# A change to a kernel

A Trainium2 kernel in raw Bass. Each change is traced through the code before it is run; then its result is given, and at the end why.

## The inputs

From the reference program:

~~~python
D_MODEL = 2048
BATCH = 1
SEQ = 256
DEPTH = 1
PLE_DIM = 256
EPS = 1e-6
N_HEADS_MLA = 16
Q_LORA = 512
KV_LORA = 512
QK_NOPE = 128
QK_ROPE = 64
V_DIM = 128
QK_DIM = QK_NOPE + QK_ROPE
ROPE_THETA = 10000.0
Q_BLOCK = 128
SSM_EXPAND = 2
D_INNER = SSM_EXPAND * D_MODEL
SSM_HEADDIM = 64
N_HEADS_SSM = D_INNER // SSM_HEADDIM
SSM_GROUPS = 8
HEADS_PER_GROUP = N_HEADS_SSM // SSM_GROUPS
D_STATE = 128
CONV_WIDTH = 4
CHUNK = 256
CONV_DIM = D_INNER + 2 * SSM_GROUPS * D_STATE
D_FF = ((8 * D_MODEL // 3 + 255) // 256) * 256
IN_SPLITS = (Q_LORA, KV_LORA, QK_ROPE, D_INNER, CONV_DIM, N_HEADS_SSM, D_MODEL, D_MODEL)
D_IN_PROJ = Q_LORA + KV_LORA + QK_ROPE + D_INNER + CONV_DIM + N_HEADS_SSM + 2 * D_MODEL
kernel_name = "hybrid_mla_ssd_gated_block"
~~~

The reference program's inputs, by name, type and shape:

~~~text
x: float32 [1, 256, 2048]
p: float32 [1, 1, 256, 256]
positions: int32 [1, 256]
mix_norm_pre: float32 [1, 2048]
mix_norm_post: float32 [1, 2048]
w_in: float32 [1, 2048, 15488]
q_norm: float32 [1, 512]
w_uq: float32 [1, 512, 3072]
kv_norm: float32 [1, 512]
w_ukv: float32 [1, 512, 4096]
conv_w: float32 [1, 4, 6144]
conv_b: float32 [1, 6144]
dt_bias: float32 [1, 64]
a_log: float32 [1, 64]
d_skip: float32 [1, 64]
ssm_norm: float32 [1, 4096]
w_attn_o: float32 [1, 2048, 2048]
w_ssm_o: float32 [1, 4096, 2048]
w_out: float32 [1, 2048, 2048]
ffn_norm_pre: float32 [1, 2048]
ffn_norm_post: float32 [1, 2048]
w_gate: float32 [1, 2048, 5632]
w_up: float32 [1, 2048, 5632]
w_down: float32 [1, 5632, 2048]
ple_norm_pre: float32 [1, 2048]
ple_norm_post: float32 [1, 2048]
w_ple_gate: float32 [1, 2048, 2048]
w_ple: float32 [1, 256, 2048]
~~~

## The kernel

This version passes the check below. Parts that the changes do not touch are left out, as marked.

~~~python
from contextlib import ExitStack
import numpy as np
import concourse.bass as bass
from concourse import mybir
F32 = mybir.dt.float32
F32R = mybir.dt.float32r
I32 = mybir.dt.int32
ALU = mybir.AluOpType
ACT = mybir.ActivationFunctionType
D_MODEL, SEQ, PLE_DIM, EPS = 2048, 256, 256, 1e-6
HEADS, Q_LORA, KV_LORA, NOPE, ROPE, VDIM = 16, 512, 512, 128, 64, 128
QK = NOPE + ROPE
# ... lines 13 to 28 left out
P = 128
KT = D_MODEL // P
NEG = -1.0e30
RING = 4
CHUNK = 1024
# ... lines 34 to 51 left out
V_MIXPRE, V_MIXPOST, V_FFPRE, V_FFPOST, V_PLPRE, V_PLPOST, V_QN, V_KVN = 0, 16, 32, 48, 64, 80, 96, 100
# ... lines 53 to 58 left out
def build(nc, x, p_in, positions, mix_norm_pre, mix_norm_post, w_in, q_norm, w_uq, kv_norm, w_ukv,
# ... lines 60 to 62 left out
    V, S, T = nc.vector, nc.scalar, nc.tensor
# ... lines 64 to 68 left out
    U0 = LO0 + RING * CHUNK * 4
# ... lines 70 to 75 left out
        at = [start]
# ... lines 77 to 85 left out
    ident, tri, ones, tri_ones = cst[:, 0:128], cst[:, 128:256], cst[:, 256:384], cst[:, 128:384]
# ... lines 87 to 95 left out
    kr, r_q, r_kv = keep[:, 0, :], keep[:, 1, :], keep[:, 2, :]
# ... lines 97 to 99 left out
    ssq = const("ssq", [P, 3, 2, 4])
    hss = const("hss", [P, 2, 2, 4])
    st = const("st", [P, 5, 4, 2])
    def at(name, shape, offset, dt=F32):
        return nc.alloc_sbuf_tensor_at(name, list(shape), dt, offset=offset)
# ... lines 105 to 139 left out
    sg = gated("sg", [P, 2, 512])
    prod = gated("prod", [P, 2, 512])
# ... lines 142 to 150 left out
    qp = attn("qp", [P, SEQ])
# ... lines 152 to 155 left out
    sc = attn("sc", [P, 2, 384])
    pt = attn("pt", [P, 2, 384])
    mx, nm, ls, rl = (attn(n, [P, 2, 2]) for n in ("mx", "nm", "ls", "rl"))
# ... lines 159 to 165 stand in the diff
    ux = at("ux", [P, 2, SEQ], T0 + 6144)
    p_tok = at("p_tok", [P, 2, PLE_DIM], U0 + 12 * 2048)
    pc = at("pc", [P, 2, 2, SEQ], U0 + 14 * 2048, F32R)
    ee = at("ee", [P, 2, D_MODEL], G0)
    ga = at("ga", [P, 2, 512], G0 + 8 * 2048)
    wpc = at("wpc", [P, D_MODEL], G0 + 12 * 2048)
    psum = nc.alloc_psum_tensor("acc", [P, 8, 512], F32)
# ... lines 173 to 178 stand in the diff
    CREDIT = {"sg_so": 1, "so_ev": 1, "sg_ao": 1, "ao_ev": 1, "ffg_ev": 1, "ffu_ev": 1, "ssm_lo": 1}
    ACCQ = (0, 1, 3, 4, 6)
    names = {}
    def sem(name):
        if name not in names:
            names[name] = nc.alloc_semaphore(name)
        return names[name]
# ... lines 186 to 197 left out
    def rope_dt(phase, it, c):
        return phase == "ssm" and isinstance(it, int) and it == 0 and c in RD_AT
    def first_x(it, c):
        return isinstance(it, int) and it == 0 and c in X_AT
    def source(phase, it, c):
        ds = bass.ds
        if phase in TURNS and isinstance(it, int):
# ... lines 205 to 264 left out
    def _(sp):
# ... lines 266 to 285 left out
        for phase, (per, its) in PHASES.items():
            if phase == "bc":
                continue
            def load(it, c):
# ... lines 290 to 297 left out
                for src in parts:
                    sp.dma_start(dst[:, :, o:o + src.shape[2]], src).then_inc(raw_in[slot], 16)
# ... lines 300 to 316 left out
    def _(pool):
# ... lines 318 to 331 left out
        pool.wait_ge(sem("ssm_lo"), GROUPS + CREDIT["ssm_lo"])
        pool.dma_start(pos_i[:, :], positions.partition_broadcast(P)).then_inc(sem("pos_in"), 16)
        pool.dma_start(rope_c[:, :], rope_in).then_inc(sem("rope_in"), 16)
        pool.wait_ge(sem("chunk_done"), BASE["wo"])
        for b in range(2):
            pool.dma_start(h[:, b, :], x.rearrange("(b p) d -> b p d", p=P)[b]).then_inc(sem("h_in"), 16)
        pool.dma_start(wp[:, :], mix_norm_post.partition_broadcast(P)).then_inc(sem("wp_in"), 16)
        pool.wait_ge(sem("chunk_done"), BASE["dn"])
        pool.dma_start(p_tok[:, :, :], p_in.rearrange("(b p) d -> p b d", p=P)).then_inc(sem("p_in"), 16)
        pool.dma_start(wp[:, :], ffn_norm_post.partition_broadcast(P)).then_inc(sem("wp_in"), 16)
        pool.wait_ge(sem("chunk_done"), BASE["pl"])
        pool.dma_start(wpc[:, :], ple_norm_post.partition_broadcast(P)).then_inc(sem("wpc_in"), 16)
    @block.tensor
    def _(pe):
        for name, n in CREDIT.items():
            pe.sem_inc(sem(name), n)
        def mm3(o, wh, wl, xh, xl, start, stop):
            T.matmul(o, wh, xh, start=start, stop=False, skip_group_check=True)
            T.matmul(o, wh, xl, start=False, stop=False, skip_group_check=True)
            return T.matmul(o, wl, xh, start=False, stop=stop, skip_group_check=True)
# ... lines 352 to 357 left out
        def chunk(phase, it, c, banks, src, kts, start, stop, cols=256):
            begin(phase, it, c)
            wh, wl = ring(c, cols)
# ... lines 361 to 371 left out
            last.then_inc(sem("chunk_done"), 1)
        def group(phase, it, c0, banks, src, k0=0, n=4, after=None):
# ... lines 374 to 386 left out
        for _ in range(14):
# ... lines 388 to 390 left out
        T.transpose(bank(7)[:, 0:16], rows[0:16, 0, :], cst[0:16, 0:16]).then_inc(sem("pv_mm"), 1)
# ... lines 392 to 400 left out
        for c_ in range(4):
# ... lines 402 to 409 left out
        def rope_dt_chunk(c_):
            begin("ssm", 0, c_)
            wh, wl = ring(c_, 128)
# ... lines 413 to 416 left out
            last.then_inc(sem("chunk_done"), 1)
# ... lines 418 to 423 left out
        def cum_sums():
# ... lines 425 to 427 left out
            T.matmul(bank(6)[:, 64:128], tri, da[:, 1, :], start=False, stop=True).then_inc(sem("cum_mm"), 1)
            T.matmul(bank(7)[0:64, 0:SEQ], da[:, 0, :], tri_ones, start=True, stop=False)
            T.matmul(bank(7)[0:64, P:SEQ], da[:, 1, :], tri, start=False, stop=True).then_inc(sem("cum_mm"), 1)
        def ssd_step(it, c_):
# ... lines 432 to 459 left out
            if c_ == 14:
                pe.wait_ge(sem("sq_sum"), it * 2)
                T.matmul(bank(7)[:, 0:256], ones, sq[:, 0, :], start=True, stop=True).then_inc(sem("ss_mm"), 1)
# ... lines 463 to 492 left out
        for c_ in range(16):
# ... lines 494 to 503 left out
        def by_tokens(phase, it, c, banks, src, k0, start, stop):
            begin(phase, it, c)
            wh, wl = ring(c, 512)
            for j in range(2):
                for blk, b in enumerate(banks):
                    t = slice(blk * P, blk * P + P)
                    x_hi, x_lo = src[:, k0 + j, 0, t], src[:, k0 + j, 1, t]
                    T.matmul(bank(b), x_hi, wh[:, j, :], start=start and j == 0, stop=False, skip_group_check=True)
                    T.matmul(bank(b), x_hi, wl[:, j, :], start=False, stop=False, skip_group_check=True)
                    last = T.matmul(bank(b), x_lo, wh[:, j, :], start=False, stop=stop and j == 1,
                                    skip_group_check=True)
            last.then_inc(sem("chunk_done"), 1)
# ... lines 516 to 521 left out
        def so_iter(it):
            head = isinstance(it, int)
            pe.wait_ge(sem("sg_so"), it + CREDIT["sg_so"])
# ... lines 525 to 528 left out
            pe.wait_ge(sem("so_ev"), it + CREDIT["so_ev"])
            for c_ in range(8, 24):
                if head and c_ == 8:
                    pe.wait_ge(sem("ssm_lo"), GROUPS - 1 + CREDIT["ssm_lo"])
                if head and c_ == 22:
                    pe.wait_ge(sem("ssm_lo"), GROUPS + CREDIT["ssm_lo"])
# ... lines 535 to 540 left out
        T.matmul(bank(4)[:, SEQ:2 * SEQ], dupk, kr[0:64, :], start=True, stop=True).then_inc(sem("krot_mm"), 1)
        pe.wait_ge(sem("rkv_ready"), 1)
        for blk in range(2):
# ... lines 544 to 547 left out
        def attn_rot(it):
            pe.wait_ge(sem("qp_ev"), it)
# ... lines 550 to 553 left out
            T.matmul(bank(6)[:, 0:SEQ], rotm, qp[:, :], start=True, stop=True).then_inc(sem("rot_mm"), 1)
        def attn_scores(it):
            pe.wait_ge(sem("kn_ev"), it)
# ... lines 557 to 561 left out
            for hd in range(2):
                for q, o, n in ((0, 0, 128), (1, 128, 256)):
                    t = slice(q * P, q * P + P)
                    T.matmul(bank(4 + hd)[:, o:o + n], qn[:, hd, t], kn[:, hd, 0:n], start=True, stop=False)
                    last = T.matmul(bank(4 + hd)[:, o:o + n], qr[:, hd, t], kpe[:, 0:n], start=False, stop=True)
                last.then_inc(sem("scores_mm"), 1)
        def attn_turn(it):
            for hd in range(2):
                pe.wait_ge(sem("pn"), it * 2 - 1 + hd)
                if hd == 1:
                    if isinstance(it, int) and it == 1:
# ... lines 573 to 575 left out
                for j in range(3):
                    last = T.transpose(bank(6 + hd)[:, j * P:j * P + P], sc[:, hd, j * P:j * P + P], ident)
                last.then_inc(sem("pt_mm"), 1)
        def attn_values(it):
            pe.wait_ge(sem("pt_ev"), it * 2)
            pe.wait_ge(sem("v_ev"), it)
            for hd in range(2):
                T.matmul(bank(7)[:, hd * SEQ:hd * SEQ + SEQ], vt[:, 0, hd, :], pt[:, hd, 0:256], start=hd == 0,
                         stop=False, skip_group_check=True)
                last = T.matmul(bank(7)[:, hd * SEQ + P:hd * SEQ + SEQ], vt[:, 1, hd, :], pt[:, hd, 256:384],
                                start=False, stop=hd == 1, skip_group_check=True)
            last.then_inc(sem("av_mm"), 1)
        def attn_main(it, c_):
            begin("at", it, c_)
            if c_ < 2:
# ... lines 591 to 597 stand in the diff
                wh, wl = ((w[:, c_ % RING, 0:768].rearrange("p (t n) -> p t n", n=2 * QK)) for w in (whi, wlo))
                for j in range(2):
                    kt = 2 * c_ + j
                    st, sp_ = kt == 0, kt == 3
                    x2 = (c[:, kt, 0, :], c[:, kt, 1, :])
                    for hd in range(2):
                        o = slice(hd * NOPE, hd * NOPE + NOPE)
# ... lines 605 to 613 stand in the diff
                    for hd in range(2):
                        o = slice(hd * NOPE, hd * NOPE + NOPE)
                        last = mm3(bank(3)[:, hd * SEQ:hd * SEQ + SEQ], wh[:, j, o], wl[:, j, o],
                                   c[:, 4 + j, 0, :], c[:, 4 + j, 1, :], j == 0 and hd == 0, j == 3 and hd == 1)
            else:
                if not (isinstance(it, int) and it == 0):
                    pe.wait_ge(sem("v_ev"), it)
                wh, wl = ring(c_, 256)
                for j in range(4):
                    for blk in range(2):
                        o, t = bank(1)[:, blk * SEQ:blk * SEQ + SEQ], slice(blk * P, blk * P + P)
                        for n_, (a_, w_) in enumerate(((0, wh), (0, wl), (1, wh))):
                            last = T.matmul(o, c[:, 4 + j, a_, t], w_[:, j, :],
                                            start=j == 0 and blk == 0 and n_ == 0,
                                            stop=j == 3 and n_ == 2 and blk == 1, skip_group_check=True)
            last.then_inc(sem("chunk_done"), 1)
        def attn_iter(it):
            attn_main(it, 0)
            if not (isinstance(it, int) and it == 1):
# ... lines 633 to 639 left out
        for c_ in range(4):
# ... lines 641 to 644 left out
        PAIR = ((0, 1), (2, 3))
        def mixed_turned(n):
# ... lines 647 to 649 left out
            for j in range(4):
                for blk in range(2):
                    o = j % 2 * SEQ + blk * P
                    last = T.transpose(bank(4 + j // 2)[:, o:o + P], prod[:, blk, j * P:j * P + P], ident)
            last.then_inc(sem("mt_mm"), 1)
        def ao_iter(it):
            if it == 0:
# ... lines 657 to 666 stand in the diff
                    attn_turn(8)
                if it and c_ == 3:
                    mixed_turned(it - 1)
# ... lines 670 to 679 stand in the diff
            ao_iter(it)
        for it in range(4):
            if it == 0:
                pe.wait_ge(sem("sg_ao"), 4 + CREDIT["sg_ao"])
            if it == 1:
                pe.wait_ge(sem("ao_ev"), 4 + CREDIT["ao_ev"])
            if it > 1:
                pe.wait_ge(sem("wo_ev"), 2 * it - 2)
                pe.wait_ge(sem("wo_sq"), 2 * it - 2)
# ... lines 689 to 695 stand in the diff
            pe.wait_ge(sem("h_new"), 8 * step + 2 * q + 2)
            if q >= 2:
                pe.wait_ge(sem("u_lo"), KT * (step + 1) + 4 * q - 4)
            b = H_BANKS[step][q % 2]
            for j in range(4):
                for blk in range(2):
                    kt = 4 * q + j
# ... lines 703 to 708 stand in the diff
            k, q = divmod(c_, 2)
# ... lines 710 to 716 stand in the diff
                for blk in range(2):
                    last = T.matmul(bank(6)[:, blk * P:blk * P + P], ones, dgr[:, blk, :], start=True, stop=True)
                last.then_inc(sem("r_row_mm"), 1)
        def ff_iter(it):
            if not isinstance(it, int):
                pe.wait_ge(sem("ffg_ev"), it + CREDIT["ffg_ev"])
            group("ff", it, 0, (4, 5) if isinstance(it, int) else (0, 1), u)
            pe.wait_ge(sem("ffu_ev"), it + CREDIT["ffu_ev"])
# ... lines 725 to 728 left out
        for n in range(4):
            for k in range(22):
                if n == 0 and k == 0:
                    pe.wait_ge(sem("ffg_ev"), 22 + CREDIT["ffg_ev"])
# ... lines 733 to 735 left out
                if n == 1 and k == 0:
                    pe.wait_ge(sem("ffu_ev"), 22 + CREDIT["ffu_ev"])
                if n > 1 and k == 0:
                    pe.wait_ge(sem("dn_ev"), 2 * n - 2)
                    pe.wait_ge(sem("dn_sq"), 2 * n - 2)
                if n == 1 and k == 2:
                    pe.wait_ge(sem("p_in"), 16)
                    for i in range(2):
                        for blk in range(2):
                            last = T.transpose(bank(4)[:, i * SEQ + blk * P:i * SEQ + blk * P + P],
                                               p_tok[:, blk, i * P:i * P + P], ident)
                    last.then_inc(sem("pt8_mm"), 1)
                by_tokens("dn", n // 2, n % 2 * 22 + k, PAIR[n % 2], g, 2 * k, k == 0, k == 21)
        def ple(c_):
            if c_ == 0:
                pe.wait_ge(sem("pc_lo"), 1)
                pe.wait_ge(sem("dn_ev"), 6)
# ... lines 753 to 755 left out
            by_tokens("pl", 0, c_, ((0, 1), (4, 5))[c_ % 2], pc, 0, True, True)
        def gate(n, c_):
# ... lines 758 to 763 left out
            by_tokens("pg", n, c_, ((0, 1), (4, 5))[n % 2], u, 2 * c_, c_ == 0, c_ == 7)
        ple(0)
        ple(1)
        h_turned(1, 0)
# ... lines 768 to 777 stand in the diff
    @block.scalar
    def _(act):
        S.preload_act_table_set("natural_log_exp_and_others")
# ... lines 781 to 786 left out
                act.wait_ge(sem("chunk_done"), num(phase, it, c) - RING + 1)
            S.activation(whi[:, slot, 0:w], raw[:, slot, 0:w], ACT.Copy).then_inc(sem("hi_ready"), 1)
        def group_end(phase, it, c_last):
            act.wait_ge(sem("chunk_done"), num(phase, it, c_last) + 1)
        def rstd(src, tmp, name, n):
            act.wait_ge(sem(name + "_ms"), n)
            S.activation(tmp, src, ACT.Ln).then_inc(sem(name + "_ln"), 1)
            act.wait_ge(sem(name + "_ln"), n)
            S.activation(tmp, tmp, ACT.Exp, scale=-0.5).then_inc(sem(name + "_r0"), 1)
        def x_square(b):
# ... lines 797 to 799 left out
            S.activation(sq_tok[:, 0:1024], x_tok[:, b, 0:1024], ACT.Square, accum_out=st0[:, b, 0:1]) \
# ... lines 801 to 806 left out
        for b in range(8):
            act.wait_ge(sem("xt_mm"), b + 1)
            for k in range(2):
                kt = 2 * b + k
                S.activation(u[:, kt, 0, :], bank(b)[:, k * SEQ:k * SEQ + SEQ], ACT.Identity,
                                 scale=pv[:, V_MIXPRE + kt:V_MIXPRE + kt + 1]).then_inc(sem("u_hi"), 1)
            if b in (0, 2, 4, 6):
                split("bc", 0, b // 2)
        def conv_first(it, tiles, banks):
            for t, b in zip(tiles, banks):
                S.activation(xs[:, t, :], bank(b)[:, 0:SEQ], ACT.Identity,
                                 scale=gp_main[:, 18 + t:19 + t], bias=gp_main[:, 24 + t:25 + t]) \
# ... lines 819 to 836 left out
        def ssm_side(it, c_):
            if c_ == 2:
                group_end("ssm", it - 1, 19)
                act.wait_ge(sem("ssm_lo"), it - 1 + CREDIT["ssm_lo"])
                S.activation(z[:, :, :], psum[:, 0:4, 0:SEQ], ACT.Silu).then_inc(sem("z_act"), 1)
# ... lines 842 to 846 left out
            if c_ == 14:
                act.wait_ge(sem("yz"), it * 4)
                S.activation(sq[:, :, :], z[:, :, :], ACT.Square).then_inc(sem("sq_ready"), 1)
            if c_ == 18:
# ... lines 851 to 853 left out
                S.activation(rs[:, 1, :], rs[:, 1, :], ACT.Exp, scale=-0.5).then_inc(sem("r0"), 1)
                act.wait_ge(sem("yn"), it * 4)
                S.activation(g[:, bass.ds(it * 4 - 4, 4), 0, :], z[:, :, :], ACT.Copy).then_inc(sem("ssm_hi"), 1)
        for c_ in range(20):
# ... lines 858 to 861 left out
            if c_ == 12:
# ... lines 863 to 867 left out
                S.activation(d_e[:, :, :], d_e[:, :, :], ACT.Exp, scale=-1.0).then_inc(sem("dt_exp"), 1)
# ... lines 869 to 877 left out
        def split_c(q):
# ... lines 879 to 887 left out
            S.activation(sqc, psum[:, b:b + 2, 0:SEQ], ACT.Square).then_inc(sem("c_sq"), 1)
        for c_ in range(20):
# ... lines 890 to 893 left out
        def so_gate(it):
            group_end("so", it, 7)
            act.wait_ge(sem("so_ev"), it + CREDIT["so_ev"])
            S.activation(sg[:, :, :], psum[:, 0:2, :], ACT.Sigmoid).then_inc(sem("sg_so"), 1)
        for c_ in range(4, 24):
            split("so", 0, c_)
            if c_ == 5:
# ... lines 901 to 903 left out
                for k, r in ((0, r_q), (1, r_kv)):
                    act.wait_ge(sem("qkv_ln"), k + 1)
                    S.activation(r, r, ACT.Exp, scale=-0.5).then_inc(sem("qkv_r0"), 1)
            if c_ == 10:
                act.wait_ge(sem("ssm_lo"), GROUPS + CREDIT["ssm_lo"])
# ... lines 909 to 918 left out
        def attn_side(it, c_):
            later = not (isinstance(it, int) and it == 1)
            if c_ == 0 and later:
                for hd in range(2):
                    act.wait_ge(sem("pt_mm"), it * 2 - 3 + hd)
                    if hd == 0 and not (isinstance(it, int) and it == 2):
# ... lines 925 to 930 left out
            if c_ == 3 and not (isinstance(it, int) and it > 8):
                for hd in range(2):
                    for q, o, n in ((0, 0, 128), (1, 128, 256)):
                        act.wait_ge(sem("smax"), it * 2 - 1 + hd)
                        S.activation(sc[:, hd, o:o + n], sc[:, hd, o:o + n], ACT.Exp,
                                     bias=nm[:, hd, q:q + 1], scale=SCALE,
                                     accum_out=ls[:, hd, q:q + 1]).then_inc(sem("pexp"), 1)
        for c_ in range(4):
            split("at", 0, c_)
        for c_ in range(4):
# ... lines 941 to 943 left out
            for c_ in range(4):
                split("at", it, c_)
                attn_side(it, c_)
# ... lines 947 to 953 stand in the diff
        for it in range(4):
            for c_ in range(16):
                split("ao", it, c_)
# ... lines 957 to 967 left out
                    ao_gate(it)
        def post_squares(phase, step, n, last_chunk, b):
            group_end(phase, *last_chunk)
# ... lines 971 to 977 stand in the diff
        def u_high(step, q, w):
            act.wait_ge(sem("ht_mm"), 4 * step + q + 1)
            b = H_BANKS[step][q % 2]
            for j in range(4):
                kt = 4 * q + j
                S.activation(u[:, kt, 0, :], bank(b + j // 2)[:, j % 2 * SEQ:j % 2 * SEQ + SEQ], ACT.Identity,
                             scale=pv[:, w + kt:w + kt + 1]).then_inc(sem("u_hi"), 1)
        def h_squares(step, q):
            for blk in range(2):
                if q:
                    act.wait_ge(sem("hsq"), 8 * step + 2 * q + blk - 1)
                S.activation(junk[2 * step][:, blk, :], h[:, blk, 512 * q:512 * q + 512], ACT.Square,
                             accum_out=hss[:, step, blk, q:q + 1]).then_inc(sem("hsq"), 1)
        for it in range(4):
            for c_ in range(8):
                split("wo", it, c_)
# ... lines 994 to 1011 stand in the diff
            group_end("ff", it, c_last)
            S.activation(gx[:, :, :], psum[:, b:b + 2, SEQ:2 * SEQ], ACT.Copy).then_inc(sem("gx_cp"), 1)
        def gate_act(it):
            act.wait_ge(sem("ffg_norm"), it + 1)
            S.activation(fg[:, :, :], fg[:, :, :], ACT.Silu).then_inc(sem("ff_act"), 1)
        def ff_side(it, c_):
            if c_ == 2:
                group_end("ff", it - 1, 7)
                S.activation(ux[:, :, :], psum[:, 2:4, SEQ:2 * SEQ], ACT.Copy).then_inc(sem("ux_cp"), 1)
# ... lines 1021 to 1023 left out
            if c_ == 6:
                gate_half(it, 3, 4 if isinstance(it, int) and it == 1 else 0)
            if c_ == 7:
                gate_act(it)
        rstd(st[:, 1, 1, :], st[:, 1, 2, :], "hn", 1)
        for c_ in range(8):
# ... lines 1030 to 1056 left out
        for c_ in range(3):
# ... lines 1058 to 1078 left out
        rstd(st[:, 3, 1, :], st[:, 3, 2, :], "hn", 2)
        split("pg", 0, 7)
        def gate_act(n):
            group_end("pg", n, 7)
            if n == 0:
                act.wait_ge(sem("pg_r"), 1)
            for blk in range(2):
                if n:
                    act.wait_ge(sem("pg_e"), 2 * n + blk - 1)
                S.activation(ga[:, blk, :], bank(n % 2 * 4 + blk), ACT.Sigmoid,
                             scale=st[:, 3, 3, blk:blk + 1]).then_inc(sem("pg_act"), 1)
        def e_squares(n):
            for blk in range(2):
                act.wait_ge(sem("pg_e"), 2 * n + blk + 1)
                if n:
                    act.wait_ge(sem("pg_sq"), 2 * n + blk - 1)
                S.activation(junk[2][:, blk, :], ee[:, blk, 512 * n:512 * n + 512], ACT.Square,
                             accum_out=ssq[:, 2, blk, n:n + 1]).then_inc(sem("pg_sq"), 1)
        act.wait_ge(sem("hsq"), 16)
        for n in range(1, 4):
            for c_ in range(8):
                split("pg", n, c_)
                if c_ == 2:
                    gate_act(n - 1)
                if c_ == 4:
# ... lines 1104 to 1110 stand in the diff
        def split(phase, it, c):
            slot, w = c % RING, width(phase, it, c)
            dve.wait_ge(sem("hi_ready"), num(phase, it, c) + 1)
# ... lines 1114 to 1116 left out
            dve.wait_ge(sem("chunk_done"), num(phase, it, c_last) + 1)
# ... lines 1118 to 1124 left out
        def newton(ms, r0, tmp, final, dst=None):
            link(V.tensor_tensor(tmp, r0, r0, ALU.mult))
            link(V.scalar_tensor_tensor(tmp, tmp, -0.5, ms, ALU.mult, ALU.mult))
            ins = V.scalar_tensor_tensor(tmp if dst is None else dst, tmp, 1.5, r0, ALU.add, ALU.mult)
            if final:
                ins.then_inc(sem(final), 1)
            else:
                link(ins)
        V.memset(warm[:, :], 0.0).then_inc(sem("warm_set"), 1)
        for b in range(2):
# ... lines 1135 to 1145 left out
            V.tensor_scalar(dg[:, b, :], ident, st0[:, b, 4:5], None, ALU.mult).then_inc(sem("dg_ready"), 1)
# ... lines 1147 to 1150 left out
            dve.wait_ge(sem("u_hi"), 2 * b + 2)
# ... lines 1152 to 1247 left out
        def y_gate(it, p):
# ... lines 1249 to 1251 left out
            V.scalar_tensor_tensor(yb[:, p % 2, :], xs[:, p, :], gp_side[:, 4 + p:5 + p],
                                       bank(7 - p % 2)[:, 0:SEQ], ALU.mult, ALU.add).then_inc(sem("y_skip"), 1)
            dve.wait_ge(sem("y_skip"), it * 4 - 3 + p)
            V.tensor_tensor(z[:, p, :], z[:, p, :], yb[:, p % 2, :], ALU.mult).then_inc(sem("yz"), 1)
        def ssm_side(it, c_):
# ... lines 1257 to 1294 left out
            if c_ == 15:
                dve.wait_ge(sem("sq_ready"), it)
                V.tensor_tensor(sq[:, 0:2, :], sq[:, 0:2, :], sq[:, 2:4, :], ALU.add).then_inc(sem("sq_sum"), 1)
                dve.wait_ge(sem("sq_sum"), it * 2 - 1)
                V.tensor_tensor(sq[:, 0, :], sq[:, 0, :], sq[:, 1, :], ALU.add).then_inc(sem("sq_sum"), 1)
# ... lines 1300 to 1321 left out
        for c_ in range(20):
# ... lines 1323 to 1344 left out
        def split_c(q):
# ... lines 1346 to 1354 left out
            if q % 2 == 0:
                V.tensor_tensor(acc, sqc[:, 0, :], sqc[:, 1, :], ALU.add).then_inc(sem("accq"), 1)
            else:
                V.tensor_tensor(acc, acc, sqc[:, 0, :], ALU.add).then_inc(sem("accq"), 1)
                dve.wait_ge(sem("accq"), ACCQ[q] + 1)
                V.tensor_tensor(acc, acc, sqc[:, 1, :], ALU.add).then_inc(sem("accq"), 1)
        for c_ in range(20):
# ... lines 1362 to 1365 left out
        def so_evac(it):
            group_end("so", it, 23)
            dve.wait_ge(sem("sg_so"), it + 1 + CREDIT["sg_so"])
            V.tensor_tensor(m[:, :, bass.ds(it * 512, 512)], psum[:, 2:4, :], sg[:, :, :], ALU.mult) \
                .then_inc(sem("so_ev"), 1)
# ... lines 1371 to 1384 left out
        for c_ in range(4, 24):
# ... lines 1386 to 1418 left out
        def keys(it):
# ... lines 1420 to 1422 left out
            V.tensor_tensor(kn[:, :, :], bank(3).rearrange("p (a s) -> p a s", a=2), both(r_kv), ALU.mult) \
                .then_inc(sem("kn_ev"), 1)
        def values(it):
# ... lines 1426 to 1428 left out
            V.tensor_tensor(vt[:, :, :, :], bank(1).rearrange("p (b a n) -> p b a n", b=2, a=2),
                            rkv_tok[:, :].unsqueeze(2).unsqueeze(3).to_broadcast([P, 2, 2, VDIM]), ALU.mult) \
                .then_inc(sem("v_ev"), 1)
        def rotate(it):
            dve.wait_ge(sem("rot_mm"), it)
            V.tensor_tensor(rt[:, 0, :], qp[:, :], cos[:, :], ALU.mult).then_inc(sem("rope_t"), 1)
# ... lines 1435 to 1438 left out
            for hd in range(2):
                half = slice(64 * hd, 64 * hd + 64)
                V.tensor_tensor(qr[half, hd, :], rt[half, 0, :], rt[half, 1, :], ALU.add) \
                    .then_inc(sem("rope_done"), 1)
        def attn_max(it):
            for hd in range(2):
                dve.wait_ge(sem("scores_mm"), it * 2 - 1 + hd)
                V.memset(pad[:, :], 0.0)
                for q, o, n in ((0, 0, 128), (1, 128, 256)):
                    V.tensor_tensor_reduce(out=sc[:, hd, o:o + n], in0=bank(4 + hd)[:, o:o + n],
                                               in1=mask_a[:, o:o + n], scale=1.0, scalar=-3.0e38,
                                               op0=ALU.add, op1=ALU.max, accum_out=mx[:, hd, q:q + 1]) \
# ... lines 1451 to 1459 left out
                V.tensor_scalar(sc[:, hd, 128:384], sc[:, hd, 128:384], rl[:, hd, 1:2], None, ALU.mult) \
                    .then_inc(sem("pn"), 1)
        def queries(it):
# ... lines 1463 to 1469 stand in the diff
            if c_ == 0:
                keys(it)
            if c_ == 1:
                if isinstance(it, int) and it == 8:
# ... lines 1474 to 1478 left out
            if c_ == 2:
                attn_max(it)
                if not (isinstance(it, int) and it == 1):
# ... lines 1482 to 1484 left out
        for c_ in range(4):
            split("at", 0, c_)
            if c_ == 0:
# ... lines 1488 to 1491 left out
                link(V.tensor_tensor(kpe[:, :], kpe[:, :], a_s[:, :], ALU.add))
# ... lines 1493 to 1499 left out
        for c_ in range(4):
# ... lines 1501 to 1509 left out
                    queries(it)
        def ao_evac(n):
            group_end("ao", n, 15)
# ... lines 1513 to 1519 stand in the diff
        def ao_rest(n):
            dve.wait_ge(sem("ao_hi"), n + 1)
            tiles = slice(16 + 4 * n, 20 + 4 * n)
            V.tensor_tensor(g[:, tiles, 1, :], turned(4), g[:, tiles, 0, :].bitcast(F32), ALU.subtract) \
                .then_inc(sem("ao_lo"), 1)
        for it in range(4):
            for c_ in range(16):
                split("ao", it, c_)
# ... lines 1528 to 1536 left out
                    ao_evac(it - 1)
                if it and c_ == 8:
                    ao_rest(it - 1)
        def post_weight(phase, n, last_chunk, b):
# ... lines 1541 to 1547 stand in the diff
        for it in range(4):
            for c_ in range(8):
                split("wo", it, c_)
                if it == 0 and c_ == 2:
                    ao_evac(3)
                if it == 0 and c_ == 5:
                    ao_rest(3)
# ... lines 1555 to 1570 stand in the diff
                V.scalar_tensor_tensor(h[:, blk, cols], m[:, blk, cols], st[:, 2 * step, 3, blk:blk + 1],
                                       h[:, blk, cols], ALU.mult, ALU.add).then_inc(sem("h_new"), 1)
        def u_low(step, q, w):
            dve.wait_ge(sem("u_hi"), KT * (step + 1) + 4 * q + 4)
            b = H_BANKS[step][q % 2]
            for j in range(4):
                kt = 4 * q + j
                V.scalar_tensor_tensor(u[:, kt, 1, :], bank(b + j // 2)[:, j % 2 * SEQ:j % 2 * SEQ + SEQ],
                                       pv[:, w + kt:w + kt + 1], u[:, kt, 0, :].bitcast(F32),
# ... lines 1580 to 1603 stand in the diff
        split("ff", 0, 6)
        split("ff", 0, 7)
        hidden_norm(1, None)
        for blk in range(2):
            last = V.tensor_scalar(dgr[:, blk, :], ident, st[:, 1, 3, blk:blk + 1], None, ALU.mult)
# ... lines 1609 to 1612 left out
        def gate_out(it, c_last, b):
            dve.wait_ge(sem("gx_cp"), it + 1)
            V.tensor_tensor(fg[:, :, :], psum[:, b:b + 2, 0:SEQ], gx[:, :, :], ALU.add).then_inc(sem("ffg_ev"), 1)
            dve.wait_ge(sem("ffg_ev"), it + 1 + CREDIT["ffg_ev"])
            V.tensor_tensor(fg[:, :, :], fg[:, :, :], both(keep[:, 2, :]), ALU.mult).then_inc(sem("ffg_norm"), 1)
        def ff_side(it, c_):
            if c_ == 6:
                gate_out(it, 3, 4 if isinstance(it, int) and it == 1 else 0)
            if c_ == 2:
                dve.wait_ge(sem("ux_cp"), it)
                V.tensor_tensor(fu[:, :, :], psum[:, 2:4, 0:SEQ], ux[:, :, :], ALU.add).then_inc(sem("ffu_ev"), 1)
                dve.wait_ge(sem("ffu_ev"), it + CREDIT["ffu_ev"])
# ... lines 1625 to 1633 left out
        for c_ in range(8):
# ... lines 1635 to 1643 left out
        for n in range(4):
            for k in range(22):
                split("dn", n // 2, n % 2 * 22 + k)
# ... lines 1647 to 1650 left out
                if n and k == 2:
                    post_weight("dn", n - 1, ((n - 1) // 2, (n - 1) % 2 * 22 + 21), n % 2 * 2 ^ 2)
                if n == 1 and k == 7:
                    dve.wait_ge(sem("pc_hi"), 1)
                    V.tensor_tensor(pc[:, :, 1, :], bank(4)[:, :].rearrange("p (k s) -> p k s", k=2),
# ... lines 1656 to 1674 stand in the diff
        u_low(1, 3, V_PLPRE)
        split("pg", 0, 5)
        split("pg", 0, 6)
        hidden_norm(2, "pg_r")
        split("pg", 0, 7)
        def gated_part(n):
            cols = slice(512 * n, 512 * n + 512)
            for blk in range(2):
                dve.wait_ge(sem("pg_act"), 2 * n + blk + 1)
                V.tensor_tensor(ee[:, blk, cols], ee[:, blk, cols], ga[:, blk, :], ALU.mult) \
                    .then_inc(sem("pg_e"), 1)
        def weighted_part(n):
            cols = slice(512 * n, 512 * n + 512)
            dve.wait_ge(sem("pg_e"), 2 * n + 2)
            V.tensor_tensor(m[:, :, cols], ee[:, :, cols], wpc[:, cols].unsqueeze(1).to_broadcast([P, 2, 512]),
                            ALU.mult).then_inc(sem("pg_w"), 1)
        for n in range(1, 4):
            for c_ in range(8):
                split("pg", n, c_)
                if c_ == 3:
                    gated_part(n - 1)
                if n == 1 and c_ == 5:
                    dve.wait_ge(sem("wpc_in"), 16)
# ... lines 1698 to 1707 stand in the diff
                                       ALU.mult, ALU.add).then_inc(sem("out_ready"), 1)
    ctx.close()
INPUTS = ["x", "p", "positions", "mix_norm_pre", "mix_norm_post", "w_in", "q_norm", "w_uq", "kv_norm", "w_ukv",
# ... lines 1711 to 1744 left out
~~~

## The check

Each version is built for the chip and then run in the instruction-level simulator with its race detector on. The run must end, and the outputs must be finite and agree with the reference within bounds. A version can fail by a data race, a semaphore race, a deadlock, NaN or inf, wrong values, a read of memory that it has not written, or a refusal by the build. The simulator fills memory that was never written with NaN and refuses most reads of bytes that still belong to an earlier tile.

## Change 1, to the kernel above

~~~diff
--- before.py
+++ after.py
@@ -159,7 +159,7 @@
     junk = [at("junk_w", [P, 2, 512], G0), at("junk_d", [P, 2, 512], U0 + 4 * 2048),
             at("junk_g", [P, 2, 512], G0 + 10 * 2048)]
     dgr = at("dgr", [P, 2, P], G0 + 4 * 2048)
-    wp = at("wp", [P, D_MODEL], U0)
+    wp = at("wp", [P, D_MODEL], U0 + 8 * 2048)
     fg = at("fg", [P, 2, SEQ], T0)
     fu = at("fu", [P, 2, SEQ], T0 + 2048)
     gx = at("gx", [P, 2, SEQ], T0 + 4096)
@@ -173,6 +173,8 @@
     def bank(b):
         return psum[:, b, :]
     H_BANKS = ((4, 6), (6, 2))
+    def q_rot_bank(it):
+        return 7 if isinstance(it, int) and it == 0 else 2
     def turned(b):
         return psum[:, b:b + 2, :].rearrange("p b (t s) -> p (b t) s", t=2)
     cum_dram = nc.dram_tensor("cum_scratch", [HEADS_SSM, SEQ], F32, kind="Internal").ap()
@@ -591,7 +593,6 @@
                 if c_ == 0:
                     if isinstance(it, int) and it == 0:
                         pe.wait_ge(sem("sg_so"), 4 + CREDIT["sg_so"])
-                        pe.wait_ge(sem("so_ev"), 4 + CREDIT["so_ev"])
                         pe.wait_ge(sem("rkvt_ev"), 1)
                     else:
                         pe.wait_ge(sem("q_ev"), it)
@@ -605,9 +606,11 @@
                         mm3(bank(0)[:, hd * SEQ:hd * SEQ + SEQ], wh[:, j, o], wl[:, j, o], *x2,
                             st and hd == 0, sp_ and hd == 1)
                     o = slice(2 * NOPE, 2 * QK)
-                    last = mm3(bank(2)[:, 0:SEQ], wh[:, j, o], wl[:, j, o], *x2, st, sp_)
+                    last = mm3(bank(q_rot_bank(it))[:, 0:SEQ], wh[:, j, o], wl[:, j, o], *x2, st, sp_)
             elif c_ == 2:
-                if not (isinstance(it, int) and it == 0):
+                if isinstance(it, int) and it == 0:
+                    pe.wait_ge(sem("so_ev"), 4 + CREDIT["so_ev"])
+                else:
                     pe.wait_ge(sem("kn_ev"), it)
                 wh, wl = ring(c_, 256)
                 for j in range(4):
@@ -657,10 +660,10 @@
                 pe.wait_ge(sem("q_ev"), 8)
                 attn_values(7)
                 attn_rot(8)
-                pe.wait_ge(sem("v_ev"), 8)
+                pe.wait_ge(sem("kn_ev"), 8)
             pe.wait_ge(sem("sg_ao"), it + CREDIT["sg_ao"])
             for c_ in range(8):
-                by_tokens("ao", it, c_, (0, 1), u, 2 * c_, c_ == 0, c_ == 7)
+                by_tokens("ao", it, c_, (2, 3), u, 2 * c_, c_ == 0, c_ == 7)
                 if it == 0 and c_ == 1:
                     attn_scores(8)
                 if it == 0 and c_ == 6:
@@ -670,10 +673,11 @@
             pe.wait_ge(sem("ao_ev"), it + CREDIT["ao_ev"])
             for c_ in range(8, 16):
                 if it == 0 and c_ == 8:
+                    pe.wait_ge(sem("v_ev"), 8)
                     pe.wait_ge(sem("o_lo"), 7)
                 if it == 0 and c_ == 15:
                     pe.wait_ge(sem("o_lo"), 8)
-                by_tokens("ao", it, c_, (2, 3), g, 2 * c_ - 16, c_ == 8, c_ == 15)
+                by_tokens("ao", it, c_, (0, 1), g, 2 * c_ - 16, c_ == 8, c_ == 15)
                 if it == 0 and c_ == 9:
                     attn_values(8)
         for it in range(4):
@@ -689,7 +693,7 @@
             for c_ in range(8):
                 if it == 0:
                     pe.wait_ge(sem("ao_lo"), c_ // 2 + 1)
-                by_tokens("wo", it, c_, PAIR[it % 2], g, 16 + 2 * c_, c_ == 0, c_ == 7)
+                by_tokens("wo", it, c_, PAIR[1 - it % 2], g, 16 + 2 * c_, c_ == 0, c_ == 7)
                 if it == 0 and c_ == 2:
                     mixed_turned(3)
         def h_turned(step, q):
@@ -703,6 +707,8 @@
                     o = j % 2 * SEQ + blk * P
                     last = T.transpose(bank(b + j // 2)[:, o:o + P], h[:, blk, kt * P:kt * P + P], ident)
             last.then_inc(sem("ht_mm"), 1)
+        for _ in range(16):
+            T.matmul(bank(7)[:, 0:P], ident, ident, start=True, stop=True)
         h_turned(0, 0)
         h_turned(0, 1)
         for c_ in range(8):
@@ -710,7 +716,7 @@
             if q == 0:
                 pe.wait_ge(sem("u_lo"), KT + 4 * k + 4)
             chunk("ff", 0, c_, PAIR[q], u, range(4 * k, 4 * k + 4), k == 0, k == 3)
-            if c_ in (1, 3):
+            if c_ in (0, 2):
                 h_turned(0, 2 + c_ // 2)
             if c_ == 6:
                 pe.wait_ge(sem("r_diag"), 1)
@@ -768,10 +774,11 @@
         ple(2)
         h_turned(1, 1)
         ple(3)
+        h_turned(1, 2)
         for c_ in range(8):
             gate(0, c_)
-            if c_ in (1, 3):
-                h_turned(1, 2 + c_ // 2)
+            if c_ == 1:
+                h_turned(1, 3)
         for n in range(1, 4):
             for c_ in range(8):
                 gate(n, c_)
@@ -947,7 +954,7 @@
         def ao_gate(it):
             group_end("ao", it, 7)
             act.wait_ge(sem("ao_ev"), it + CREDIT["ao_ev"])
-            S.activation(sg[:, :, :], psum[:, 0:2, :], ACT.Sigmoid).then_inc(sem("sg_ao"), 1)
+            S.activation(sg[:, :, :], psum[:, 2:4, :], ACT.Sigmoid).then_inc(sem("sg_ao"), 1)
         def ao_hi(n):
             act.wait_ge(sem("mt_mm"), n + 1)
             S.activation(g[:, 16 + 4 * n:20 + 4 * n, 0, :], turned(4), ACT.Copy).then_inc(sem("ao_hi"), 1)
@@ -971,7 +978,7 @@
             for blk in range(2):
                 if n:
                     act.wait_ge(sem(phase + "_sq"), 2 * n + blk - 1)
-                if blk == 1:
+                if blk == 1 and n < 3:
                     act.wait_ge(sem(phase + "_ev"), 2 * n + 1)
                 S.activation(junk[step][:, blk, :], bank(b + blk), ACT.Square,
                              accum_out=ssq[:, step, blk, n:n + 1]).then_inc(sem(phase + "_sq"), 1)
@@ -994,18 +1001,19 @@
                 if it == 0 and c_ == 5:
                     ao_hi(3)
                 if it and c_ == 2:
-                    post_squares("wo", 0, it - 1, (it - 1, 7), it % 2 * 2 ^ 2)
+                    post_squares("wo", 0, it - 1, (it - 1, 7), it % 2 * 2)
         S.preload_act_table_set("natural_log_exp_and_others")
         for c_ in range(3):
             split("ff", 0, c_)
-        post_squares("wo", 0, 3, (3, 7), 2)
+        post_squares("wo", 0, 3, (3, 7), 0)
         rstd(st[:, 0, 1, :], st[:, 0, 2, :], "tot", 1)
         split("ff", 0, 3)
-        act.wait_ge(sem("wo_sq"), 8)
         for q in range(4):
             u_high(0, q, V_FFPRE)
             if q:
                 split("ff", 0, 3 + q)
+            if q == 0:
+                act.wait_ge(sem("wo_sq"), 8)
             h_squares(0, q)
         split("ff", 0, 7)
         def gate_half(it, c_last, b):
@@ -1104,7 +1112,10 @@
                     e_squares(n - 1)
         gate_act(3)
         S.preload_act_table_set("natural_log_exp_and_others")
-        e_squares(3)
+        act.wait_ge(sem("pg_e"), 7)
+        act.wait_ge(sem("pg_sq"), 5)
+        S.activation(junk[2][:, 0, :], ee[:, 0, 1536:2048], ACT.Square, accum_out=ssq[:, 2, 0, 3:4]) \
+            .then_inc(sem("pg_sq"), 1)
         rstd(st[:, 4, 1, :], st[:, 4, 2, :], "tot", 3)
     @block.vector
     def _(dve):
@@ -1463,7 +1474,7 @@
             group_end("at", it, 1)
             if not (isinstance(it, int) and it == 0):
                 dve.wait_ge(sem("scores_mm"), it * 2)
-            V.tensor_tensor(qp[:, :], bank(2)[:, 0:SEQ], r_q, ALU.mult).then_inc(sem("qp_ev"), 1)
+            V.tensor_tensor(qp[:, :], bank(q_rot_bank(it))[:, 0:SEQ], r_q, ALU.mult).then_inc(sem("qp_ev"), 1)
             V.tensor_tensor(qn[:, :, :], bank(0)[:, :].rearrange("p (a n) -> p a n", a=2), both(r_q), ALU.mult) \
                 .then_inc(sem("q_ev"), 1)
         def attn_side(it, c_):
@@ -1513,7 +1524,7 @@
             dve.wait_ge(sem("sg_ao"), n + 1 + CREDIT["sg_ao"])
             if n:
                 dve.wait_ge(sem("mt_mm"), n)
-            V.tensor_tensor(prod[:, :, :], psum[:, 2:4, :], sg[:, :, :], ALU.mult).then_inc(sem("ao_ev"), 1)
+            V.tensor_tensor(prod[:, :, :], psum[:, 0:2, :], sg[:, :, :], ALU.mult).then_inc(sem("ao_ev"), 1)
             dve.wait_ge(sem("ao_ev"), n + 1 + CREDIT["ao_ev"])
             V.tensor_tensor(prod[:, :, :], prod[:, :, :], m[:, :, 512 * n:512 * n + 512], ALU.add) \
                 .then_inc(sem("mixed"), 1)
@@ -1541,7 +1552,7 @@
             group_end(phase, *last_chunk)
             cols = slice(512 * n, 512 * n + 512)
             for blk in (1, 0):
-                if blk == 0:
+                if blk == 0 and n < 3:
                     dve.wait_ge(sem(phase + "_sq"), 2 * n + 1)
                 V.tensor_tensor(m[:, blk, cols], bank(b + blk), wp[:, cols], ALU.mult) \
                     .then_inc(sem(phase + "_ev"), 1)
@@ -1555,16 +1566,21 @@
                 if it == 1 and c_ == 2:
                     dve.wait_ge(sem("wp_in"), 16)
                 if it and c_ == 2:
-                    post_weight("wo", it - 1, (it - 1, 7), it % 2 * 2 ^ 2)
-        def mean_square(k, sums, name):
+                    post_weight("wo", it - 1, (it - 1, 7), it % 2 * 2)
+        def rstd(k, sums, name, n, final):
             link(V.tensor_reduce(out=st[:, k, 0, :], in_=sums, axis=mybir.AxisListType.X, op=ALU.add))
             V.tensor_scalar(st[:, k, 1, :], st[:, k, 0, :], 1.0 / D_MODEL, EPS, ALU.mult, ALU.add) \
                 .then_inc(sem(name + "_ms"), 1)
-        def total(n, step, phase):
+            dve.wait_ge(sem(name + "_r0"), n)
+            newton(st[:, k, 1, :], st[:, k, 2, :], st[:, k, 3, :], final)
+        def last_square(phase, step, src):
+            dve.wait_ge(sem(phase + "_sq"), 6)
+            V.tensor_tensor_reduce(out=junk[step][:, 1, :], in0=src, in1=src, scale=1.0, scalar=0.0,
+                                   op0=ALU.mult, op1=ALU.add, accum_out=ssq[:, step, 1, 3:4]) \
+                .then_inc(sem(phase + "_sq"), 1)
+        def total(step, phase):
             dve.wait_ge(sem(phase + "_sq"), 8)
-            mean_square(2 * step, ssq[:, step, :, :], "tot")
-            dve.wait_ge(sem("tot_r0"), n)
-            newton(st[:, 2 * step, 1, :], st[:, 2 * step, 2, :], st[:, 2 * step, 3, :], None)
+            rstd(2 * step, ssq[:, step, :, :], "tot", step + 1, None)
         def add_quarter(step, q):
             cols = slice(512 * q, 512 * q + 512)
             for blk in range(2):
@@ -1580,24 +1596,22 @@
                                        ALU.mult, ALU.subtract).then_inc(sem("u_lo"), 1)
         def hidden_norm(n, final):
             dve.wait_ge(sem("hsq"), 8 * n)
-            k = 2 * n - 1
-            mean_square(k, hss[:, n - 1, :, :], "hn")
-            dve.wait_ge(sem("hn_r0"), n)
-            newton(st[:, k, 1, :], st[:, k, 2, :], st[:, k, 3, :], final)
+            rstd(2 * n - 1, hss[:, n - 1, :, :], "hn", n, final)
         for c_ in range(3):
             split("ff", 0, c_)
-        post_weight("wo", 3, (3, 7), 2)
-        total(1, 0, "wo")
-        dve.wait_ge(sem("wo_ev"), 8)
+        total(0, "wo")
+        dve.wait_ge(sem("wo_ev"), 6)
         dve.wait_ge(sem("h_in"), 32)
         add_quarter(0, 0)
         split("ff", 0, 3)
         add_quarter(0, 1)
+        post_weight("wo", 3, (3, 7), 0)
         u_low(0, 0, V_FFPRE)
         add_quarter(0, 2)
         u_low(0, 1, V_FFPRE)
+        dve.wait_ge(sem("wo_ev"), 8)
+        add_quarter(0, 3)
         split("ff", 0, 4)
-        add_quarter(0, 3)
         u_low(0, 2, V_FFPRE)
         split("ff", 0, 5)
         u_low(0, 3, V_FFPRE)
@@ -1656,19 +1670,20 @@
                                     pc[:, :, 0, :].bitcast(F32), ALU.subtract).then_inc(sem("pc_lo"), 1)
         for c_ in range(3):
             split("pl", 0, c_)
-        post_weight("dn", 3, (1, 43), 2)
-        total(2, 1, "dn")
-        dve.wait_ge(sem("dn_ev"), 8)
+        total(1, "dn")
+        dve.wait_ge(sem("dn_ev"), 6)
         add_quarter(1, 0)
         split("pl", 0, 3)
+        post_weight("dn", 3, (1, 43), 2)
         add_quarter(1, 1)
         split("pg", 0, 0)
         u_low(1, 0, V_PLPRE)
         add_quarter(1, 2)
         split("pg", 0, 1)
         u_low(1, 1, V_PLPRE)
+        dve.wait_ge(sem("dn_ev"), 8)
+        add_quarter(1, 3)
         split("pg", 0, 2)
-        add_quarter(1, 3)
         split("pg", 0, 3)
         u_low(1, 2, V_PLPRE)
         split("pg", 0, 4)
@@ -1698,10 +1713,15 @@
                 if c_ == 5:
                     weighted_part(n - 1)
         gated_part(3)
-        weighted_part(3)
-        total(3, 2, "pg")
-        dve.wait_ge(sem("pg_w"), 4)
+        dve.wait_ge(sem("pg_e"), 8)
+        last_square("pg", 2, ee[:, 1, 1536:2048])
+        total(2, "pg")
         for q in range(4):
+            if q == 0:
+                dve.wait_ge(sem("pg_w"), 3)
+            if q == 3:
+                weighted_part(3)
+                dve.wait_ge(sem("pg_w"), 4)
             cols = slice(512 * q, 512 * q + 512)
             for blk in range(2):
                 V.scalar_tensor_tensor(m[:, blk, cols], m[:, blk, cols], st[:, 4, 3, blk:blk + 1], h[:, blk, cols],
~~~

### Trace

1. Diff order.
- `wp` moves from U0 to U0+8*2048.
- `q_rot_bank`: bank 7 for attention step 0, else bank 2, used by PE and by `queries`.
- The `so_ev` wait moves from at-chunk 0 to at-chunk 2.
- ao halves swap banks: u-half to (2,3), g-half to (0,1). `v_ev` 8 moves later and `kn_ev` 8 takes its place.
- wo uses `PAIR[1 - it % 2]`.
- Sixteen dummy matmuls go into bank 7; `h_turned` calls move earlier in ff and pg.
- ACT: `ao_gate`, `post_squares` banks, the n=3 handshake, the `wo_sq` 8 wait, and the last square.
- DVE: `queries`, `ao_evac`, `post_weight`, the `rstd`/`last_square`/`total` helpers, and reordered tails for wo, dn and pg.

2. `wp` bytes. [P,2048] fp32 is 8192 bytes, so it covers U0+8*2048 to U0+12*2048. `junk_d` holds 4..6, `p_tok` 12..13, `pc` 14..16: no overlap. The declaration of `u` is left out; 16 tiles of 2*256 fp32 are 2048 bytes each, and these offsets suggest it starts at U0, so `wp` would lie over u tiles 8..11. The first load waits `chunk_done` BASE["wo"], after all ao reads of u; the second waits BASE["dn"], after ff.

3. Can `u_high(0, 2)`, writing tiles 8..11, overrun the last read of `wp`? It waits `ht_mm` 3, from `h_turned(0, 2)`, which waits `h_new` 6, from `add_quarter(0, 2)`. DVE issues that after `post_weight("wo", 3, ...)`; the Trainium skill's VectorE page gives this engine a strict FIFO. For step 1, `u_high(1, 2)` needs `h_new` 14 from `add_quarter(1, 2)`, again behind `post_weight("dn", 3, ...)`. Closed both times.

4. Bank 7 in attention step 0. PE waits `sg_so` 5 and `rkvt_ev` 1, then writes bank 0 and bank 7. `sg_so` 5 frees banks 0 and 1; bank 7 is outside the so banks 0..3. The lines that make `rkvt_ev` are left out. `queries(0)` reads bank 7 through the same function and `it`, so writer and reader agree. Step 1 waits `q_ev` 1, after that read, so later turns and values into bank 7 follow it. Step 1's bank 2 write comes after step 0's chunk 2, which waits `so_ev` 5; the same wait covers bank 3 for the keys.

5. ao. At it=0, `q_ev` 8 frees banks 0 and 2 (`qp_ev` is issued earlier on DVE) and `kn_ev` 8 frees bank 3. Chunk 8 writes (0,1) after `v_ev` 8, which frees bank 1. Later trips: `sg_ao` it+1 means gate it-1 has read (2,3); `ao_ev` it+1 means evacuation it-1 has read (0,1). `ao_gate` reads `psum[:, 2:4, :]` and `ao_evac` reads `psum[:, 0:2, :]`. Consistent.

6. wo banks: it=0 (2,3), it=1 (0,1), it=2 (2,3), it=3 (0,1). Guards are `sg_ao` 5 for (2,3), `ao_ev` 5 for (0,1), then `wo_ev`/`wo_sq` 2 and 4. Consumers with `it % 2 * 2`: it=1 gives n=0 bank 2; it=2 gives n=1 bank 0; it=3 gives n=2 bank 2; the tail n=3 bank 0. All match.

7. Does ff chunk 0, writing (0,1), hit the unread wo result? It waits `u_lo` 20, the end of `u_low(0, 0)`, issued after `post_weight("wo", 3, (3, 7), 0)`, itself behind `wo_sq` 8. Both readers are finished.

8. n=3 without the handshake: can ACT and DVE meet in one bank, which the Trainium skill's PSUM page calls a collision even for two reads? `total` waits `_sq` 8 before DVE issues `post_weight`, for wo and for dn, so both ACT squares precede any DVE read. For n<3 the alternation stays.

9. Column coverage. `wo_ev` 6 means n=0..2, columns 0..1535, which are quarters 0..2; quarter 3 waits 8. dn is the same. `total(step)` passes `step + 1`, giving `tot` counts 1, 2, 3, matching ACT's first and last printed calls; the dn call on ACT is left out.

10. Dummy matmuls: bank 7 was last used by `attn_values(8)`. PE has waited `o_lo` 8 at ao chunk 15; the o evacuation lines are left out, but that wait was already the release point. fp32 `ident` on both sides matches the fp32 `ones`/`dgr` matmul. `h_turned(0, 1)` later writes banks 6 and 7 from the same queue; nothing reads the dummies.

11. ff deadlock check. PE chunk 0 needs `u_lo` 20; then `h_turned(0, 2)` needs `h_new` 6 and `u_lo` 20. DVE reaches `add_quarter(0, 2)` right after `u_low(0, 0)`. Chunk 2 needs `u_lo` 24, from `u_low(0, 1)` and ACT's `u_high(0, 1)`, which needs `ht_mm` 2. Then `h_turned(0, 3)` needs `h_new` 8, now before `split("ff", 0, 4)` on DVE. ACT's split 4 needs only chunk 0. Chunk 4 needs `u_lo` 28 through `ht_mm` 3, already given. No cycle.

12. pl/pg. `h_turned(1, 1)` writes banks (2,3) after `h_new` 12, behind the moved `post_weight("dn", 3)`. `h_turned(1, 2)` precedes gate 0: it needs `h_new` 14 and `u_lo` 36. On DVE those follow `split("pg", 0, 0)` and `u_low(1, 0)`, both of which gate(0,0) needs itself, so neither can depend on a gate. `h_turned(1, 3)` after gate(0,1) needs `u_lo` 40 and `h_new` 16, behind split pg 1 and `u_low(1, 1)`, which gates 1 and 2 need. ACT's order there is partly left out, but the same argument covers it.

13. Last square. ACT waits `pg_e` 7 and `pg_sq` 5, squares blk 0 and makes one increment. DVE waits `pg_e` 8 and `pg_sq` 6, squares blk 1 into `junk[2][:, 1, :]` and makes one. Could the two increments confuse a wait? The first six are all ACT's, and DVE's comes only after 6, so thresholds 5 and 6 mean what they say; 8 is the full total. The sixth increment is e_squares(2) blk 1, the previous writer of that junk half. The slice ends at G0+12*2048, where `wpc` begins. The operands share a start partition, and the call form is that of `attn_max`.

14. Output tail: `pg_w` 3 covers quarters 0..2; `weighted_part(3)` waits `pg_e` 8, and quarter 3 waits `pg_w` 4. ACT may still read `ee`, but DVE only reads it there.

15. Weighing: no printed line leaves an access unordered, a count unreachable or a bank mismatched. The riskiest new access is wo's third result in banks (0,1), which ff chunk 0 overwrites; `pe.wait_ge(sem("u_lo"), KT + 4 * k + 4)` with the DVE order closes it. Residual doubt lies in left-out users of bank 7 and of the bytes at U0+8*2048. The forecast is a pass.

Verdict before the run: it passes the check (chance of passing: 87 in 100).

### Result

The version passed the check. It also gave the right result on a Trainium2 chip.

## Why change 1 passed

A near version failed with a data race:

~~~text
RaceCondition: Single-core race (core 0)
WRITE(u_67) without proper synchronization with prior op READ(wp_127) which is DVE instruction #1310, but this WRITE is only synchronized with DVE instructions through #1306.
Prior Instruction I-10959 : DVE TensorTensor wait:S[chunk_done]>=404 out=[dt.float32@m_69_set+3584:[[4096, 128], [1, 512]]] in=[dt.float32@acc_set+512:[[4096, 128], [1, 512]], dt.float32@wp_127_set+1536:[[2048, 128], [1, 512]]] op=AluOpType.mult  update:S[wo_ev]++1
[cut]
~~~

From that version to this one:

~~~diff
--- before.py
+++ after.py
@@ -160,5 +160,5 @@
             at("junk_g", [P, 2, 512], G0 + 10 * 2048)]
     dgr = at("dgr", [P, 2, P], G0 + 4 * 2048)
-    wp = at("wp", [P, D_MODEL], U0)
+    wp = at("wp", [P, D_MODEL], U0 + 8 * 2048)
     fg = at("fg", [P, 2, SEQ], T0)
     fu = at("fu", [P, 2, SEQ], T0 + 2048)
~~~

The riskiest edit moves `post_weight("wo", 3, (3, 7), 0)` behind `add_quarter(0, 0)` and `add_quarter(0, 1)`. That call still reads `wp`, which lies over tiles of `u`.

In the near version `wp` began at `U0`. `u_high(0, 0)` rewrites tiles 0..3 after `ht_mm` 1, which needs only `h_new` 2, from `add_quarter(0, 0)`. The message's reader takes `wp` from element 1536 and PSUM from element 512 into `m` at 3584 = 2048 + 1536: block 1, quarter 3, bank 1, so that very call. Its bytes from 6144 would be tile 3. The write is named only as `u_67`, so `u_high(0, 0)` is likely. Four DVE instructions run from #1307 to #1310, which fits one split, two of `add_quarter(0, 1)` and the read, with #1306 ending `add_quarter(0, 0)`.

`at("wp", [P, D_MODEL], U0 + 8 * 2048)` puts `wp` over tiles 8..11. Their first writer, `u_high(0, 2)`, waits `ht_mm` 3, whose `h_turned(0, 2)` waits `h_new` 6, issued by DVE after the `wp` read. The `dn` tail has the same shape with `h_new` 14. The deciding order is the code's semaphore chain plus DVE's in-order queue, a skill rule. Before the change `post_weight` preceded every `add_quarter` of its step, which protected `wp` at `U0`.

The trace in hindsight. The forecast was right. Step 3 decided it, following `ht_mm` 3 and `h_new` 6, then 14, back past the last `wp` read; the near version's race confirms that this was the danger.

Step 3 cites "the Trainium skill's VectorE page gives this engine a strict FIFO"; the TensorE and PSUM pages state that rule. Step 15 says "wo's third result in banks (0,1)": the third, it=2, is in (2,3); the one in (0,1) that ff chunk 0 overwrites is the fourth, it=3. Step 15 also ranks that above `wp`, the place where a near version did break. Step 14 says of `weighted_part(3)` that "ACT may still read `ee`": it cannot, because `total(2, "pg")` has already waited `pg_sq` 8, which includes ACT's last square; the slip is harmless.

Steps 4, 10 and 12 leaned on left-out lines (`rkvt_ev`, `o_lo`, gate and ACT order), and step 2 on the unseen start of `u`. The pass settles these for the simulated run; `u_67` against `wp_127` confirms the overlap.

To carry over. When a late read of a buffer is moved behind the signals that release the tiles lying over it, follow the first overwriting tile's semaphore count back and check that the signalling instruction is issued after that read.
